# A change to a kernel

A Trainium2 kernel in raw Bass. Each change is traced through the code before it is run; then its result is given, and at the end why.

## The inputs

From the reference program:

~~~python
D_MODEL = 1024
BATCH = 1
SEQ = 256
DEPTH = 1
DEC_BATCH = 8
DEC_SEQ = 4
PAST_LEN = 2048
PAGE_SIZE = 128
D_PLE = 256
EPS = 1e-6
CONV_W = 4
W_LRU = D_MODEL
LRU_BLOCKS = 8
LRU_BW = W_LRU // LRU_BLOCKS
LRU_C = 8.0
D_INNER = 2 * D_MODEL
SSD_HEADDIM = 64
SSD_HEADS = D_INNER // SSD_HEADDIM
SSD_GROUPS = 8
SSD_HPG = SSD_HEADS // SSD_GROUPS
SSD_STATE = 128
SSD_GN = SSD_GROUPS * SSD_STATE
SSD_CONV_DIM = D_INNER + 2 * SSD_GN
SSD_CHUNK = 128
IN_COLS = 2 * W_LRU + D_INNER + SSD_CONV_DIM + SSD_HEADS + 2 * D_MODEL
N_EGROUPS = 4
EXP_PER_GROUP = 4
N_EXPERTS = N_EGROUPS * EXP_PER_GROUP
TOP_K = 2
D_FF_E = 512
kernel_name = 'hybrid_rglru_ssd_hmoe_step'
~~~

The reference program's inputs, by name, type and shape:

~~~text
x_prompt: float32 [1, 256, 1024]
x_sample: float32 [8, 4, 1024]
state_lru_h: float32 [1, 8, 1024]
state_lru_conv: float32 [1, 8, 3, 1024]
state_ssd: float32 [1, 8, 32, 64, 128]
state_ssd_conv: float32 [1, 8, 3, 4096]
p_prompt: float32 [1, 1, 256, 256]
p_sample: float32 [1, 8, 4, 256]
g_mix: float32 [1, 1024]
w_in: float32 [1, 1024, 10272]
lru_conv_w: float32 [1, 4, 1024]
lru_conv_b: float32 [1, 1024]
lru_wa: float32 [1, 8, 128, 128]
lru_ba: float32 [1, 1024]
lru_wx: float32 [1, 8, 128, 128]
lru_bx: float32 [1, 1024]
lru_lambda: float32 [1, 1024]
ssd_conv_w: float32 [1, 4, 4096]
ssd_conv_b: float32 [1, 4096]
ssd_dt_bias: float32 [1, 32]
ssd_A_log: float32 [1, 32]
ssd_D: float32 [1, 32]
ssd_norm_g: float32 [1, 2048]
w_br_lru: float32 [1, 1024, 1024]
w_br_ssd: float32 [1, 2048, 1024]
w_out: float32 [1, 1024, 1024]
g_ffn: float32 [1, 1024]
w_router_g: float32 [1, 1024, 4]
b_router_g: float32 [1, 4]
w_router_e: float32 [1, 1024, 16]
b_router_e: float32 [1, 16]
w1: float32 [1, 16, 1024, 512]
w3: float32 [1, 16, 1024, 512]
w2: float32 [1, 16, 512, 1024]
w_ple_proj: float32 [1, 256, 1024]
g_ple: float32 [1, 1024]
g_ple_gate: float32 [1, 1024]
w_ple_gate: float32 [1, 1024, 1024]
g_final: float32 [1024]
~~~

## The kernel

This version passes the check below. Parts that the changes do not touch are left out, as marked.

~~~python
from contextlib import ExitStack
import numpy as np
import concourse.bass as bass
from concourse import mybir
F32 = mybir.dt.float32
F32R = mybir.dt.float32r
I32 = mybir.dt.int32
ALU = mybir.AluOpType
ACT = mybir.ActivationFunctionType
AX = mybir.AxisListType
ds = bass.ds
P = 128
D = 1024
KC = D // P
NP = 256
NB, NT = 8, 4
NS = NB * NT
T = NP + NS
QC = 2
TOK = [(0, P), (P, P), (NP, NS)]
G = 8
H = 32
PAD = 3 + NP + NB * (3 + NT)
SMP = 3 + NP
CVW = PAD - 3
EPS = 1e-6
NE, NEG, EPG, FF = 16, 4, 4, 512
FC = FF // P
S = 64
XSTEPS = (2 * T - 1) // S
CPE = -(-T // S)
TB = 96
TK = [(0, TB), (TB, TB), (2 * TB, TB)]
BT = 4
SB = BT * S
LS = 2 * BT
NPR = 6
RING = 2 * NPR
O_LRU, O_LGATE, O_Z, O_XS = 0, 1024, 2048, 4096
O_B, O_C, O_DT, O_GA, O_GB = 6144, 7168, 8192, 8224, 9248
IN_COLS = 10272
C_SW, C_SB, C_LW, C_NG, C_GMIX, C_GFFN, C_GPLE, C_GPG, C_GFIN, C_LB, C_BA, C_BX, C_LAM, C_END = (
    0, 128, 160, 192, 208, 216, 224, 232, 240, 248, 256, 264, 272, 280)
K_ID, K_TRI, K_NEG, K_TRIS, K_NEGS, K_BM, K_TIE, K_ONE = 0, 128, 256, 384, 416, 448, 456, 460
K_IOTA = 588
K_ER, K_DR, K_LT, K_ROW = (K_IOTA + SB + 16 * i for i in range(4))
K_THR = K_ROW + 1
K_END = K_THR + CPE - 1
# ... lines 49 to 61 left out
    c[:, K_ER:K_ER + NE] = S * np.arange(NE) - 1
    c[:, K_DR:K_DR + NE] = (NE - 1) * S - S * np.arange(NE)
    c[:, K_LT:K_LT + 16] = (np.arange(4)[None, :] < np.arange(4)[:, None]).ravel()
    c[:, K_ROW] = np.arange(P) % S
    c[:, K_THR:K_END] = S * np.arange(1, CPE)
    return c
class Signal:
    def __init__(self, sem, per=0, credit=0):
        self.sem, self.per, self.credit = sem, per, credit
    def at(self, g, k):
        return g * self.per + (k + self.credit)
class Chain:
    def __init__(self, eng, sem):
        self.eng, self.sem, self.base, self.k, self.g, self.per = eng, sem, 0, 0, 0, 0
    def enter(self, g, per):
        self.base += self.k
        self.g, self.per, self.k = g, per, 0
    def enter_second(self, g, per):
        self.enter(g, per)
        self.base -= per
    def peel(self, g):
        self.g, self.k = g, 0
    def leave(self, steps):
        assert self.k <= self.per, (self.k, self.per)
        self.base += (steps - 1) * self.per + self.k
        self.g, self.per, self.k = 0, 0, 0
    def __call__(self, ins):
        self.k += 1
        ins.then_inc(self.sem, 1)
        self.eng.wait_ge(self.sem, self.g * self.per + (self.base + self.k))
    def tell(self, ins, sig, k):
        ins.then_inc(sig.sem, 1)
        self.eng.wait_ge(sig.sem, sig.at(self.g, k))
    def step(self, ins, steps, name):
        ins.then_inc(steps.sem, 1)
        self.eng.wait_ge(steps.sem, steps.at(name))
class Steps:
    def __init__(self, sem, names):
        self.sem, self.names = sem, list(names)
    def at(self, name):
        return self.names.index(name) + 1
def build(nc, a):
    with ExitStack() as ctx:
        def sb(name, shape):
            return ctx.enter_context(nc.sbuf_tensor(name, shape, F32))
        def sem(name):
            return ctx.enter_context(nc.semaphore(name))
        def sig(name, per=0, credit=0):
            return Signal(sem(name), per, credit)
        bank = [ctx.enter_context(nc.psum_tensor(f"bank{i}", [P, 512], F32)) for i in range(8)]
        bP, bT, bCB, bCU, bY, bYO = bank[0:2], bank[2], bank[3], bank[4], bank[5:7], bank[7]
        NSLOT = 12
        mixer, moe = ExitStack(), ExitStack()
        def sbm(name, shape):
            return mixer.enter_context(nc.sbuf_tensor(name, shape, F32))
        def sbe(name, shape, dt=F32):
            return moe.enter_context(nc.sbuf_tensor(name, shape, dt))
        wb = sb("wb", [P, 6, KC, P])
        wr = sb("wr", [P, KC, 20])
        cst = sb("cst", [P, K_END])
        par = sb("par", [P, C_END])
        xT = sb("xT", [P, KC, T])
        over_hT = ExitStack()
        hT = over_hT.enter_context(nc.sbuf_tensor("hT", [P, KC, T], F32))
        over_hT.close()
        hTR = ctx.enter_context(nc.sbuf_tensor("hTR", [P, KC, T], F32R))
# ... lines 128 to 138 left out
        TT = sb("TT", [P, T])
# ... lines 140 to 142 left out
        steps = ctx.enter_context(nc.sbuf_tensor("steps", [1, NE + XSTEPS + 1], I32))
        whi = [mixer.enter_context(nc.sbuf_tensor(f"whi{i}", [P, D], F32R)) for i in range(2)]
        wlo = [mixer.enter_context(nc.sbuf_tensor(f"wlo{i}", [P, D], F32R)) for i in range(2)]
        over_arena = ExitStack()
        arena = over_arena.enter_context(nc.sbuf_tensor("arena", [P, 7616], F32))
        over_arena.close()
        arenaR = mixer.enter_context(nc.sbuf_tensor("arenaR", [P, 7616], F32R))
# ... lines 150 to 152 left out
        h_hi = mixer.enter_context(nc.sbuf_tensor("h_hi", [P, KC, T], F32R))
        h_lo = mixer.enter_context(nc.sbuf_tensor("h_lo", [P, KC, T], F32R))
# ... lines 155 to 158 left out
        TM = sbm("TM", [P, 3, 3, H])
        cumT = sbm("cumT", [H, T])
        pads = [sbm(f"pad{i}", [P, PAD]) for i in range(5)]
        cv = [sbm(f"cv{i}", [P, PAD]) for i in range(2)]
        xbc = [sbm(f"xbc{i}", [P, T + 2 * NS * (i < 3)]) for i in range(4)]
        zs = sbm("zs", [P, 2, T])
# ... lines 165 to 173 left out
        br_lo = smalls.enter_context(nc.sbuf_tensor("br_lo", [P, 24, T], F32R))
# ... lines 175 to 183 left out
        AB = sbe("AB", [P, 2, 3])
# ... lines 185 to 191 left out
        br_hi = halves.enter_context(nc.sbuf_tensor("br_hi", [P, 24, T], F32R))
# ... lines 193 to 207 left out
        def wblk(s_):
            return wb[:, s_] if s_ < 6 else wb2[:, (s_ - 4) % 6]
        def wflat(s_):
            return wblk(s_).rearrange("p a b -> p (a b)")
        def wpair(m):
            if m < 3:
                return wb[:, 2 * m:2 * m + 2].rearrange("p u a b -> p (u a b)")
            if m < NPR:
                at = (2 * m - 4) % 6
                return wb2[:, at:at + 2].rearrange("p u a b -> p (u a b)")
            return (wb3a[:, m - NPR] if m < 8 else wb3[:, m - 8]).rearrange("p u a b -> p (u a b)")
# ... lines 219 to 253 left out
        XB = [0, 1, 2, 4, 5, 6, 7, 0]
        EB = [0, 1, 2, 4, 5, 6]
        R4 = [bT, bCB, bCU, bYO]
        bX, bG, bGT, bE = bank[0], bank[2], bank[3], bank[4]
        BACK = [bank[1], bank[5], bank[6], bank[7]]
        BR = UP = [(bP[0], bP[1]), (bY[0], bY[1])]
        BR_LO = [0, 4, 5, 1, 2, 3]
        def rv(o, n, pat=None, **kw):
            w = rt[:, o:o + n]
            return w.rearrange(pat, **kw) if pat else w
# ... lines 264 to 268 left out
        r_sl, r_ov = (rv(828 + 48 * i, 48, "p (c e) -> p c e", c=3) for i in range(2))
        r_pr = r_gt[:, 0:96].rearrange("p (i c e) -> p i c e", i=2, c=3)
        r_le = rt[0:1, 180:180 + XSTEPS * NE].rearrange("p (s e) -> p s e", s=XSTEPS)
        r_st = rt[0:1, 420:420 + XSTEPS]
        landed = [sem(f"landed{s}") for s in range(NSLOT)]
        used = [sem(f"used{s}") for s in range(NSLOT)]
        nload = [0] * NSLOT
        ncons = [0] * NSLOT
        d_cst, d_x, d_par, d_row, d_small, d_wdt, d_wr = (
            sem("d_cst"), sem("d_x"), sem("d_par"), sem("d_row"), sem("d_small"), sem("d_wdt"), sem("d_wr"))
        d_plr = sem("d_plr")
        d_out = sem("d_out")
        gate_landed = sem("gate_landed")
        sin_landed, state_out = sem("sin_landed"), sem("state_out")
        pe_pro = Steps(sem("pe_pro"), [f"x{k}" for k in range(KC)] + ["par", "hist", "rms", "dt", "atok", "cum", "tm"])
        act_pro = Steps(sem("act_pro"), [f"sq{k}" for k in range(KC)] + ["rs", "A"] + [f"hh{k}" for k in range(KC)] + ["z", "ln", "dte"])
        dve_pro = Steps(sem("dve_pro"), [f"x{k}" for k in range(KC)] + ["par", "hist"] + [f"hT{k}" for k in range(KC)]
                        + ["hl", "ax", "u", "soft", "aT", "atok", "cum", "dteT", "tm"])
        dve_ch, act_ch, pool_ch = sem("dve_ch"), sem("act_ch"), sem("pool_ch")
        w_large, w_small = sig("w_large", 10), sig("w_small", 10)
        projected = sig("projected", 10, 2)
        proj_free = sig("proj_free", 10, 2)
        pad_hist = sig("pad_hist", 5)
        conv_done = sig("conv_done", 5, 5)
        stashed = sig("stashed", 5, 5)
        silu_done = sig("silu_done", 4, 4)
        y_done = sig("y_done", 1, 1)
        T_ready, T_free = sig("T_ready", 9), sig("T_free", 9, 1)
        CU_ready, CU_free = sig("CU_ready", 6, 3), sig("CU_free", 6, 1)
        CB_ready, CB_free = sig("CB_ready", 2), sig("CB_free", 1, 1)
        Y_ready, Y_free = sig("Y_ready", 3), sig("Y_free", 3, 1)
        YO_ready, YO_free = sig("YO_ready", 1, 1), sig("YO_free", 1, 1)
        diff_ready = sig("diff_ready", 2)
        dg_ready = sig("dg_ready", 1)
        SN = [(bCU, CU_ready, CU_free, 5), (bT, T_ready, T_free, 9), (bCU, CU_ready, CU_free, 6), (bY[0], Y_ready, Y_free, 3)]
        masked = sig("masked", 3)
        decay_ready = sig("decay_ready", 3)
        W_ready = sig("W_ready", 3)
        xdte_ready = sig("xdte_ready", 3)
        bm_ready = sig("bm_ready", 1)
        stack_hi, stack_lo = sig("stack_hi", 2), sig("stack_lo", 2)
        sdec_ready = sig("sdec_ready", 2)
        lru_act = sig("lru_act", 1)
        m2_ready = sig("m2_ready", 1)
        m_ready = sig("m_ready", 1)
        gelu_ready = sig("gelu_ready", 1)
        lru_tail = sig("lru_tail", 1, 1)
# ... lines 316 to 342 left out
        LAST = [bank[i] for i in (0, 5, 6, 7, 2, 3, 1, 4)]
        GB = [bank[0], bank[5]]
        OUT = [bank[i] for i in (7, 2, 3, 1, 4, 6)]
# ... lines 346 to 370 left out
        BLOCKS = [(O_XS, 256), (O_XS + 128, 256), (O_B, 128), (O_C, 128), (O_LRU, 128),
                  (O_Z, 256), (O_Z + 128, 256), (O_LGATE, 128), (O_GA, 128), (O_GB, 128)]
        def branch_blocks(eng, split):
            with eng.Fori(0, 3) as i:
                for s in range(6):
                    split(i, s, (s + 2) % 6)
            for s in range(4):
                split(3, s, s + 2)
# ... lines 379 to 402 left out
            def load(s, dst, src):
                if nload[s] > 0:
                    sp_.wait_ge(used[s], nload[s])
                eng.dma_start(dst, src).then_inc(landed[s], 16)
                nload[s] += 1
# ... lines 408 to 441 left out
            def branch(j, o, free):
                for s, src in ((o, w_lru[:, :, ds(j * P, P)]), (o + 1, w_ssd[:, 0:8, ds(j * P, P)]),
                               (o + 2, w_ssd[:, 8:16, ds(j * P, P)])):
                    free(s)
                    eng.dma_start(wblk(s), src).then_inc(landed[s], 16)
            def last_step(s):
                if s < 5:
                    sp_.wait_ge(w_small.sem, w_small.at(G, s - 4))
# ... lines 450 to 461 left out
                def split_before(s):
                    sp_.wait_ge(b_small.sem, b_small.at(i, s + 1 - 6))
# ... lines 464 to 475 left out
            def expert_pair(i, e):
                if i < 4:
                    w, h = (w1, w3)[i % 2], i // 2
                    return w[e, :, 4 * h:4 * h + 4, :]
                return w2[e, :, 2 * (i - 4):2 * (i - 4) + 2, :]
            def pair_load(m, src):
                n = src.shape[1]
                eng.dma_start(wpair(m).rearrange("p (k f) -> p k f", k=n), src).then_inc(w_land[m], 16)
# ... lines 484 to 494 left out
            def pair_free(q, j, i):
                sp_.wait_ge(w_free.sem, w_free.at(q, 4 * j + (i // 2 + 1 if i < 4 else i - 1)))
# ... lines 497 to 527 left out
        def _(pool):
# ... lines 529 to 533 left out
            with pool.Fori(0, G) as g:
                ch.enter(g, 5)
                for i, (src, at) in enumerate(((cstS, 2 * g), (cstS, 2 * g + 1), (cstS, g + 16), (cstS, g + 24), (cstL, g))):
                    pool.wait_ge(conv_done.sem, g * 5 + (i + 1))
                    pool.wait_ge(stashed.sem, g * 5 + (i + 1))
                    v = pads[i][:, SMP:PAD].rearrange("p (b r) -> p b r", r=7)[:, :, 0:3]
                    ch.tell(eng.tensor_copy(v, src[:, :, ds(at, 1)].rearrange("p (b r) o -> p b (r o)", r=3)), pad_hist, i + 1)
                pool.wait_ge(CU_ready.sem, CU_ready.at(g, -3))
                ch.tell(eng.tensor_tensor(Dg, cumS.bitcast(F32).unsqueeze(1).to_broadcast([2 * H, 4, T]),
                                          eye2[:, ds(g * 4, 4)].unsqueeze(2).to_broadcast([2 * H, 4, T]), ALU.mult), dg_ready, 1)
                for i, (dst, at) in enumerate(((stS, 2 * g), (stS, 2 * g + 1), (stS, g + 16), (stS, g + 24), (stL, g))):
                    pool.wait_ge(proj_free.sem, proj_free.at(g, i + 1))
                    ch(eng.tensor_copy(dst[:, 0:3, ds(at, 1)].rearrange("p r o -> p (r o)"), pads[i][:, NP:NP + 3]))
                    v = pads[i][:, SMP:PAD].rearrange("p (b r) -> p b r", r=7)[:, :, 4:7]
                    ch.tell(eng.tensor_copy(dst[:, 3:27, ds(at, 1)].rearrange("p (b r) o -> p b (r o)", r=3), v), stashed, i + 1)
                for c, (t0, n) in enumerate(TOK):
# ... lines 550 to 585 left out
        def _(act):
# ... lines 587 to 597 left out
            act.wait_ge(pe_pro.sem, pe_pro.at("rms"))
            ch(act_f(rsP[:], bCB[:, 0:T], ACT.Ln, bias=EPS, scale=1.0 / D))
            ch.step(act_f(rsP[:], rsP[:], ACT.Exp, scale=-0.5), act_pro, "rs")
            act.wait_ge(d_small, 48)
            ch.step(act_f(Acol, hc[:, 1:2], ACT.Exp), act_pro, "A")
# ... lines 603 to 605 left out
            def large(g, b):
                act.wait_ge(landed[b % 10 % 5], g * 32 + 16 * (1 + b // 5))
                act_f(whi[b % 2][:], wflat(b % 10 % 5), ACT.Copy).then_inc(w_large.sem, 1)
            large(0, 0)
            large(0, 1)
            act.sem_inc(proj_free.sem, 2)
            act.wait_ge(dve_pro.sem, dve_pro.at("ax"))
            ch.step(act_f(sp[2], sp[1], ACT.Exp, scale=-1.0), act_pro, "z")
            act.wait_ge(dve_pro.sem, dve_pro.at("u"))
            ch.step(act_f(sp[4], sp[3], ACT.Ln), act_pro, "ln")
            act.wait_ge(dve_pro.sem, dve_pro.at("dteT"))
            ch.step(act_f(dteT, dteT, ACT.Exp), act_pro, "dte")
            act.sem_inc(silu_done.sem, 4)
            act.sem_inc(T_free.sem, 1)
            act.sem_inc(CB_free.sem, 1)
            def samples(v):
                return v.rearrange("p (b t) -> p b t", t=NT)
            def new_tokens(v, r0):
                return v[:, SMP:PAD].rearrange("p (b r) -> p b r", r=7)[:, :, r0:r0 + NT]
            def evac(g, i):
                act.wait_ge(projected.sem, projected.at(g, i + 1))
                large(g, i + 2)
                n = i % 10
                act.wait_ge(conv_done.sem, conv_done.at(g, i + 1 - 5 if i < 10 else n + 1))
                act.wait_ge(stashed.sem, stashed.at(g, i + 1 - 5 if i < 10 else n + 1))
                ch(act_f(pads[n][:, 3:SMP], bP[n % 2][:, 0:NP], ACT.Copy))
                ch.tell(act_f(new_tokens(pads[n], 3), samples(bP[n % 2][:, NP:T]), ACT.Copy), proj_free, i + 1)
            def root(g):
                act_f(rsg, rsg, ACT.Sqrt, bias=EPS, scale=1.0 / 256).then_inc(rs_ready.sem, 1)
            def group(g, first, last):
                def silu(i):
                    act.wait_ge(conv_done.sem, conv_done.at(g, i + 1))
                    ch(act_f(xbc[i][:, 0:NP], cv[i % 2][:, 0:NP], ACT.Silu))
                    if i < 3:
                        ch.tell(act_f(xbc[i][:, NP:NP + 3 * NS].rearrange("p (r b t) -> p r b t", r=3, t=NT),
                                      new_tokens(cv[i % 2], 0).unsqueeze(1).to_broadcast([P, 3, NB, NT]), ACT.Silu), silu_done, i + 1)
                    else:
                        ch.tell(act_f(samples(xbc[i][:, NP:T]), new_tokens(cv[i % 2], 0), ACT.Silu), silu_done, i + 1)
                def decay(c):
                    act.wait_ge(masked.sem, masked.at(g, c + 1))
                    t = tw[:, c, :] if c < 2 else tws[:]
                    ch.tell(act_f(t, t, ACT.Exp), decay_ready, c + 1)
                def raw(i, dst):
                    act.wait_ge(projected.sem, projected.at(g, i + 1))
                    large(g, i + 2)
                    ch.tell(act_f(dst, bP[i % 2][:, 0:T], ACT.Copy), proj_free, i + 1)
                def from_T(k, dst, n):
                    act.wait_ge(T_ready.sem, T_ready.at(g, k))
                    ch.tell(act_f(dst, bT[:, 0:n], ACT.Copy), T_free, k)
                act.wait_ge(YO_ready.sem, YO_ready.at(g, 0))
                act.wait_ge(y_done.sem, y_done.at(g, 0))
# ... lines 657 to 663 left out
                for j in range(2):
                    act.wait_ge(projected.sem, projected.at(g, 6 + j))
                    large(g, 7 + j)
                    if j == 0:
                        act.wait_ge(lru_tail.sem, lru_tail.at(g, 0))
                    ch.tell(act_f(zs[:, j, :], bP[(5 + j) % 2][:, 0:T], ACT.Silu), proj_free, 6 + j)
                act.wait_ge(Y_ready.sem, Y_ready.at(g, 1))
                ch(act_f(rr[:], bY[0][:, 0:T], ACT.Sigmoid, bias=par[:, ds(g + C_BA, 1)]))
                ch.tell(act_f(ii[:], bY[1][:, 0:T], ACT.Sigmoid, bias=par[:, ds(g + C_BX, 1)]), Y_free, 1)
                ch(act_f(TT[:], rr[:], ACT.Tanh, scale=kc2[:, 1, ds(g, 1)]))
                ch.tell(act_f(aS[:], rr[:], ACT.Exp, scale=kc2[:, 0, ds(g, 1)]), lru_act, 1)
                def decay_rows(c):
                    n = TOK[c][1]
                    act.wait_ge(diff_ready.sem, diff_ready.at(g, c))
                    for h in range(2):
                        p = slice(64 * h, 64 * h + 64)
                        ins = act_f(ex[p, :, P * (c - 1):P * (c - 1) + n],
                                    bCU[p, 0:4 * n].rearrange("p (j h q) -> p j h q", j=2, h=2)[:, :, h, :], ACT.Exp)
                    ch.tell(ins, CU_free, c + 1)
# ... lines 683 to 704 left out
                ch.tell(act_f(gl[:], gl[:], ACT.Gelu_apprx_tanh), gelu_ready, 1)
                ch(act_f(cv[1][:, 0:1], cv[1][:, 1:2], ACT.Silu))
                act.wait_ge(y_done.sem, y_done.at(g, 1))
                ch.tell(act_f(tw[:, :, 0:T], yb[:, ds(2 * g, 2), :], ACT.Square), sq_ready, 1)
# ... lines 709 to 713 left out
            evac(0, 1)
            ch.enter(0, 12)
            group(0, True, False)
            with act.Fori(1, G - 1) as g:
                ch.enter_second(g, 12)
                group(g, False, False)
            ch.peel(G - 1)
# ... lines 721 to 730 left out
            def branch_large(i, s, slot):
                act.wait_ge(landed[slot], i * 16 + 16 * (2 * G * (slot < 5) + (s + 2) // 6 + 1))
                act.wait_ge(b_done.sem, b_done.at(i, s + 1))
                act_f(whi[s % 2][:], wflat(slot), ACT.Copy).then_inc(b_large.sem, 1)
            branch_blocks(act, branch_large)
            act.wait_ge(gates_ready, 2)
            def square_x2(j):
                act.wait_ge(dve_mid.sem, dve_mid.at(f"x2_{j}"))
                ch.step(act_f(sq[:, j, :], xT[:, j, :], ACT.Square, scale=1.0 / 32), act_mid, f"sqf{j}")
            square_x2(0)
            square_x2(1)
# ... lines 742 to 757 left out
            act.wait_ge(pe_mid.sem, pe_mid.at("route"))
            ch.step(act_f(rsF[0:TB], bY[0][0:TB, 60:63], ACT.Sqrt, bias=EPS), act_mid, "rsq")
            act.wait_ge(dve_mid.sem, dve_mid.at("rsF"))
            def hi(i):
                c, hf = i // 2, i % 2
                act.wait_ge(pe_mid.sem, pe_mid.at(f"ht{i}"))
                ch.step(act_f(htok[:, c, 512 * hf:512 * hf + 512], R4[i % 4][0:TB, :], ACT.Identity, scale=rsF[0:TB, c:c + 1]), act_mid, f"hi{i}")
            for i in range(4):
                hi(i)
# ... lines 767 to 774 left out
            def x_out(u, n, b, dst):
                act.wait_ge(gathered.sem, n)
                act_f(dst[:, 2 * u:2 * u + 2, :].rearrange("p k s -> p (k s)"), b[:, :], ACT.Copy).then_inc(x_ready.sem, 1)
            for i in range(BT):
                x_out(i, i + 1, X0[i], xq[0])
            act.wait_ge(pe_mid.sem, pe_mid.at("erms"))
            ch(act_f(rs2, bank[6][:, 0:T], ACT.Ln, bias=EPS, scale=1.0 / D))
            ch.step(act_f(rs2, rs2, ACT.Exp, scale=-0.5), act_mid, "ers")
            act.wait_ge(pe_mid.sem, pe_mid.at("wrow"))
            ch(act_f(WABrow[:, 0, :], bank[7][:, 0:T], ACT.Copy))
# ... lines 785 to 798 left out
            for j in X3:
                act.wait_ge(dve_end.sem, dve_end.at(f"x3_{j}"))
                ch.step(act_f(sq[:, j, :], xT[:, j, :], ACT.Square, scale=1.0 / 32), act_end, f"sg{j}")
            ch(act_f(gl[:, 0:1], ones[:, 0:1], ACT.Ln))
            act.wait_ge(pe_end.sem, pe_end.at("grms"))
            ch(act_f(rs, bank[6][:, 0:T], ACT.Ln, bias=EPS))
            ch.step(act_f(rs, rs, ACT.Exp, scale=-0.5), act_end, "grs")
            def square_x4(j):
                act.wait_ge(dve_end.sem, dve_end.at(f"x4_{j}"))
                ch.step(act_f(sq[:, j, :], xT[:, j, :], ACT.Square, scale=1.0 / 32), act_end, f"sy{j}")
            for j in range(8):
                if j >= 1:
# ... lines 811 to 815 left out
            act.wait_ge(pe_end.sem, pe_end.at("yrms"))
            ch(act_f(rsy[:, 0:2], bank[0][:, T:T + 2], ACT.Sqrt, bias=EPS))
            ch.step(act_f(rsy[0:NS, 2:3], bank[0][0:NS, T + 2:T + 3], ACT.Sqrt, bias=EPS), act_end, "yrt")
            act.wait_ge(dve_end.sem, dve_end.at("yrs"))
            for c, (t0, n) in enumerate(TOK):
                ch.step(act_f(yrow[0:n, c, 0:512], OUT[2 * c][0:n, :], ACT.Identity, scale=rsy[0:n, c:c + 1]), act_end, f"out{2 * c}")
        @block.vector
        def _(dve):
            v = nc.vector
            ch = Chain(dve, dve_ch)
            for k in range(KC):
                dve.wait_ge(pe_pro.sem, pe_pro.at(f"x{k}"))
                v.tensor_copy(xT[:, k, :], bank[XB[k]][:, 0:T]).then_inc(dve_pro.sem, 1)
            dve.wait_ge(pe_pro.sem, pe_pro.at("par"))
            ch.step(v.tensor_copy(par[:], bank[4][:, 0:C_END]), dve_pro, "par")
            for i in range(5):
                ch(v.memset(pads[i][:, 0:3], 0.0))
            ch(v.memset(sp[0], 0.0))
            dve.wait_ge(pe_pro.sem, pe_pro.at("hist"))
# ... lines 835 to 839 left out
            def norm(dst, src, col, r, steps, name):
                for k in range(KC):
                    v.scalar_tensor_tensor(out=dst[:, k, :], in0=src[:, k, :], scalar=par[:, col + k:col + k + 1],
                                           in1=r, op0=ALU.mult, op1=ALU.mult).then_inc(steps.sem, 1)
                assert steps.at(f"{name}{KC - 1}") == steps.at(f"{name}0") + KC - 1
            dve.wait_ge(act_pro.sem, act_pro.at("rs"))
            norm(ya, xT, C_GMIX, rsP[:], dve_pro, "hT")
# ... lines 847 to 850 left out
            def small(g, b):
                s = b % 10 % 5
                dve.wait_ge(w_large.sem, w_large.at(g, b + 1))
                v.tensor_tensor(wlo[b % 2][:], wflat(s), whi[b % 2][:].bitcast(F32), ALU.subtract).then_inc(w_small.sem, 1)
# ... lines 855 to 858 left out
            ch(v.tensor_scalar(sp[0][0:H, 0:T], bank[4][0:H, 0:T], hc[:, 0:1], None, ALU.add))
            ch(v.tensor_scalar(sp[0][:, T:T + 8], par[:, C_LAM:C_LAM + 8], -1.0, None, ALU.mult))
            ch.step(v.scalar_tensor_tensor(out=sp[1], in0=sp[0], scalar=-1.0, in1=sp[0], op0=ALU.mult, op1=ALU.max), dve_pro, "ax")
            dve.wait_ge(act_pro.sem, act_pro.at("z"))
# ... lines 863 to 884 left out
            ct = cumT[:, NP:T].rearrange("p (b t) -> p b t", t=NT)
            ch.step(v.tensor_tensor(dteT[:, NP:T].rearrange("p (b t) -> p b t", t=NT), ct[:, :, NT - 1:NT].to_broadcast([H, NB, NT]),
                                    ct, ALU.subtract), dve_pro, "dteT")
            ch(v.tensor_copy(cumS, bank[6][0:2 * H, 0:T]))
            ch(v.tensor_tensor(cumS[H:2 * H, :], bank[6][H:2 * H, 0:T], cumS[H:2 * H, :].bitcast(F32), ALU.subtract))
            ch(v.tensor_copy(oneR, cst[0:2 * H, K_ONE:K_ONE + P]))
            ch(v.tensor_copy(eye2[0:H], ident[0:H, 0:H]))
            ch(v.tensor_copy(eye2[H:2 * H], ident[H:2 * H, H:2 * H]))
            dve.wait_ge(pe_pro.sem, pe_pro.at("tm"))
            tmb = bank[7][:, 0:9 * H].rearrange("p (k c h) -> p k c h", k=3, c=3)
            ch(v.tensor_copy(TM[:, :, 0:2, :].rearrange("p k c h -> p k (c h)"), tmb[:, :, 0:2, :].rearrange("p k c h -> p k (c h)")))
            ch.step(v.tensor_copy(TM[0:3 * NS, :, 2, :], tmb[0:3 * NS, :, 2, :]), dve_pro, "tm")
            dve.sem_inc(conv_done.sem, 5)
            dve.sem_inc(y_done.sem, 1)
            dve.sem_inc(CU_free.sem, 1)
            dve.sem_inc(Y_free.sem, 1)
            dve.sem_inc(YO_free.sem, 1)
            dve.sem_inc(lru_tail.sem, 1)
            def new_tokens(w):
                return w[:, SMP:PAD].rearrange("p (b r) -> p b r", r=7)[:, :, 0:NT]
            def samples(w):
                return w.rearrange("p (b t) -> p b t", t=NT)
            def conv(g, i, wcol, stride, bcol, at, n=0):
                dve.wait_ge(proj_free.sem, proj_free.at(g, i + 1 + 10 * n))
                dve.wait_ge(pad_hist.sem, pad_hist.at(g, i + 1 + 5 * n))
                dve.wait_ge(silu_done.sem, silu_done.at(g, i - 1 + 4 * n))
                x, y = pads[i], cv[i % 2]
                w = lambda k: par[:, ds(at + (wcol + k * stride), 1)]
                ch(v.tensor_scalar(y[:, 0:CVW], x[:, 0:CVW], w(0), par[:, ds(at + bcol, 1)], ALU.mult, ALU.add))
                for k in (1, 2):
                    ch(v.scalar_tensor_tensor(out=y[:, 0:CVW], in0=x[:, k:k + CVW], scalar=w(k), in1=y[:, 0:CVW],
                                              op0=ALU.mult, op1=ALU.add))
                if i < 4:
                    ch.tell(v.scalar_tensor_tensor(out=y[:, 0:CVW], in0=x[:, 3:3 + CVW], scalar=w(3), in1=y[:, 0:CVW],
                                                   op0=ALU.mult, op1=ALU.add), conv_done, i + 1 + 5 * n)
                else:
                    ch(v.scalar_tensor_tensor(out=u[:, 0:NP], in0=x[:, 3:3 + NP], scalar=w(3), in1=y[:, 0:NP],
                                              op0=ALU.mult, op1=ALU.add))
                    xs_ = x[:, SMP:PAD].rearrange("p (b r) -> p b r", r=7)[:, :, 3:7]
                    ch.tell(v.scalar_tensor_tensor(out=samples(u[:, NP:T]), in0=xs_, scalar=w(3), in1=new_tokens(y),
                                                   op0=ALU.mult, op1=ALU.add), conv_done, i + 1 + 5 * n)
            small(0, 2)
            conv(0, 0, C_SW, 32, C_SB, 0)
            small(0, 3)
            def norm_rows(g):
                dve.wait_ge(rs_ready.sem, rs_ready.at(g, 0))
                ch(v.reciprocal(rsg, rsg))
                for j in range(2):
                    t = yb[:, ds(2 * g + (j - 2), 1), :].rearrange("p o t -> p (o t)")
                    ch(v.scalar_tensor_tensor(out=t, in0=t, scalar=par[:, ds(2 * g + (C_NG + j - 2), 1)], in1=rsg,
                                              op0=ALU.mult, op1=ALU.mult))
            def group(g, first, last):
                def tokens(c):
                    n = TOK[c][1] if c < 2 else 3 * NS
                    dve.wait_ge(T_ready.sem, T_ready.at(g, c + 1))
                    ch(v.tensor_tensor(xdt[0:n, c, :].rearrange("p (h e) -> p h e", h=4), bT[0:n, 0:256].rearrange("p (h e) -> p h e", h=4),
                                       TM[0:n, 0, c, ds(g * 4, 4)].unsqueeze(2).to_broadcast([n, 4, 64]), ALU.mult))
                    ch.tell(v.tensor_copy(btok[0:n, c, :], bT[0:n, 256:384]), T_free, c + 1)
                def diff(c):
                    n = TOK[c][1]
                    t = tw[:, c, :] if c < 2 else tws[:]
                    dve.wait_ge(CU_ready.sem, CU_ready.at(g, c + 1))
                    ins = v.tensor_tensor(t.rearrange("p (h q) -> p h q", h=4), bCU[0:n, 0:4 * n].rearrange("p (h q) -> p h q", h=4),
                                          TM[0:n, 1, c, ds(g * 4, 4)].unsqueeze(2).to_broadcast([n, 4, n]), ALU.subtract)
                    ch.tell(ins, CU_free, 1) if c == 0 else ch.tell(ins, diff_ready, c)
                def weights(c):
                    t0, n = TOK[c]
                    t = tw[:, c, :] if c < 2 else tws[:]
                    dve.wait_ge(decay_ready.sem, decay_ready.at(g, c + 1))
                    dve.wait_ge(CB_ready.sem, CB_ready.at(g, 1))
                    t4 = t.rearrange("p (h q) -> p h q", h=4)
                    ch.tell(v.tensor_tensor(t4, t4, bCB[0:n, t0:t0 + n].unsqueeze(1).to_broadcast([n, 4, n]), ALU.mult), W_ready, c + 1)
                conv(g, 1, C_SW, 32, C_SB, 2 * g + 1)
                small(g, 4)
                conv(g, 2, C_SW, 32, C_SB, g + 16)
                small(g, 5)
                conv(g, 3, C_SW, 32, C_SB, g + 24)
                small(g, 6)
                conv(g, 4, C_LW, 8, C_LB, g)
                small(g, 7)
                tokens(0)
# ... lines 966 to 999 left out
                def new_states(k):
                    j, hf = k // 2, k % 2
                    b, ready, free, n = SN[k]
                    dve.wait_ge(ready.sem, ready.at(g, n))
                    dve.wait_ge(sdec_ready.sem, sdec_ready.at(g, j + 1))
                    t = Snew[:, j, 4 * hf:4 * hf + 4, :].rearrange("p b n -> p (b n)")
                    ch.tell(v.tensor_tensor(t, t, b[:, :], ALU.add), free, n)
# ... lines 1007 to 1011 left out
                h0 = h0T[:, :, ds(g, 1)].rearrange("p b o -> p (b o)")
                ch(v.tensor_tensor(rr[:, 0:NB], aS[:, NP:T:NT], h0, ALU.mult))
                ch(v.tensor_tensor(ii[:, NP:T:NT], ii[:, NP:T:NT], rr[:, 0:NB], ALU.add))
                ch(v.memset(aS[:, 0:1], 0.0))
                ch(v.memset(aS[:, NP:T:NT], 0.0))
                ch(v.tensor_tensor_scan(rr[:], aS[:], ii[:], 0.0, ALU.mult, ALU.add))
                dve.wait_ge(YO_ready.sem, YO_ready.at(g, 1))
                ch.tell(v.tensor_tensor(yot, bYO[:, 0:320].rearrange("p (j t) -> p j t", j=2), ex[:], ALU.mult), YO_free, 1)
                ch(v.tensor_tensor(yb[:, ds(2 * g, 2), P:T], yb[:, ds(2 * g, 2), P:T], yot, ALU.add))
                dve.wait_ge(proj_free.sem, proj_free.at(g, 7))
                ch.tell(v.tensor_tensor(yb[:, ds(2 * g, 2), :], yb[:, ds(2 * g, 2), :], zs[:], ALU.mult), y_done, 1)
                if not last:
                    small(g, 12)
                new_states(1)
                new_states(2)
                new_states(3)
                ch(v.tensor_copy(hfin[:, 0:1, ds(g, 1)].rearrange("p b o -> p (b o)"), rr[:, NP - 1:NP]))
                ch(v.tensor_copy(hfin[:, 1:9, ds(g, 1)].rearrange("p b o -> p (b o)"), rr[:, NP + NT - 1:T:NT]))
                if not last:
                    conv(g, 0, C_SW, 32, C_SB, 2 * g + 2, n=1)
                    small(g, 13)
                dve.wait_ge(gelu_ready.sem, gelu_ready.at(g, 1))
                ch.tell(v.tensor_tensor(ya[:, ds(g, 1), :].rearrange("p o t -> p (o t)"), rr[:], gl[:], ALU.mult), lru_tail, 1)
            ch.enter(0, 38)
            group(0, True, False)
            with dve.Fori(1, G - 1) as g:
                ch.enter_second(g, 38)
                group(g, False, False)
            ch.peel(G - 1)
            group(G - 1, False, True)
            norm_rows(G)
            dve.sem_inc(lru_tail.sem, 1)
            ch.leave(G)
            dve.sem_inc(b_small.sem, 6 + 2)
            dve.sem_inc(br_done.sem, 2)
            for t in range(6):
                y = (ya[:, 4 * t:4 * t + 4, :] if t < 2 else yb[:, 4 * t - 8:4 * t - 4, :])
                dve.wait_ge(br_large.sem, br_large.at(0, t + 1))
                if t == 3:
                    dve.wait_ge(state_out, 16 * 3 * G + 1)
                v.tensor_tensor(br_lo[:, 4 * BR_LO[t]:4 * BR_LO[t] + 4, :], y, br_hi[:, 4 * t:4 * t + 4, :].bitcast(F32), ALU.subtract).then_inc(br_small.sem, 1)
            def branch_step(i, n):
                def branch_small(s):
                    dve.wait_ge(b_large.sem, b_large.at(i, s + 3))
                    slot = (s + 2) % 6
                    v.tensor_tensor(wlo[s % 2][:], wflat(slot), whi[s % 2][:].bitcast(F32), ALU.subtract).then_inc(b_small.sem, 1)
                for s in range(3):
                    branch_small(s)
                if n == 6:
                    merge(i, 0)
# ... lines 1062 to 1066 left out
            def merge(i, jj):
                dve.wait_ge(gates_ready, 2)
                dve.wait_ge(b_done.sem, b_done.at(i, 3 * jj + 3))
                ch(v.tensor_tensor(u[:], BR[jj][0][:, 0:T], ga[:, ds(2 * i + jj, 1), :].rearrange("p o t -> p (o t)"), ALU.mult))
                ch(v.tensor_tensor(ii[:], BR[jj][1][:, 0:T], gb[:, ds(2 * i + jj, 1), :].rearrange("p o t -> p (o t)"), ALU.mult))
                ch.tell(v.tensor_tensor(mg[:, ds(2 * i + jj, 1), :].rearrange("p o t -> p (o t)"), u[:], ii[:], ALU.add), br_done, jj + 1)
            with dve.Fori(0, 3) as i:
                ch.enter(i, 4)
                branch_step(i, 6)
            ch.peel(3)
            branch_step(3, 4)
            ch.leave(4)
            def sum_x2(j):
                dve.wait_ge(act_mid.sem, act_mid.at(f"sqf{j}"))
                ins = v.tensor_copy(accf, sq[:, 0, :]) if j == 0 else v.tensor_tensor(accf, accf, sq[:, j, :], ALU.add)
                ch.step(ins, dve_mid, f"acc{j}")
            for j in range(8):
                dve.wait_ge(used[6 + j % 4], 1 + j // 4)
                ch.step(v.tensor_tensor(xT[:, j, :], xT[:, j, :], R4[j % 4][:, 0:T], ALU.add), dve_mid, f"x2_{j}")
                ch.step(v.tensor_scalar(xg[:, j, :], xT[:, j, :], par[:, C_GFFN + j:C_GFFN + j + 1], None, ALU.mult), dve_mid, f"xf{j}")
                if j > 0:
                    sum_x2(j - 1)
# ... lines 1089 to 1129 left out
            def match_slots(last):
                for c in range(3):
                    ch(v.tensor_scalar(eA[:, c, :], iota, AB[0:TB, 0, c:c + 1], None, ALU.is_equal))
                for c in range(3):
                    ch(v.scalar_tensor_tensor(out=pick[:, c, :], in0=iota, scalar=AB[0:TB, 1, c:c + 1], in1=eA[:, c, :],
                                              op0=ALU.is_equal, op1=ALU.add))
                last(v.tensor_scalar(AB[0:TB], AB[0:TB], -float(SB), None, ALU.add))
# ... lines 1137 to 1158 left out
            for k in range(KC):
                ch(v.scalar_tensor_tensor(out=eT[:, k, :], in0=eT[:, k, :], scalar=par[:, C_GPLE + k:C_GPLE + k + 1],
                                          in1=rs2, op0=ALU.mult, op1=ALU.mult))
            dve.wait_ge(act_mid.sem, act_mid.at("wrow"))
            dve.wait_ge(gathered.sem, BT)
            match_slots(lambda ins: ch.tell(ins, picked, 1))
            with dve.Fori(0, n_loops) as q:
                ch.enter(q, 3 * LS + 6 * 2)
                for j in range(LS):
                    for p in range(4):
# ... lines 1169 to 1186 left out
            for p in range(4):
# ... lines 1188 to 1191 left out
                for h in range(2):
                    j = p + 4 * h
                    v.tensor_scalar(hT[:, j, :], xT[:, j, :], par[:, C_GPG + j:C_GPG + j + 1], None, ALU.mult).then_inc(dve_end.sem, 1)
            dve.wait_ge(act_end.sem, act_end.at("grs"))
            def gate_in(j):
                dve.wait_ge(gate_done, j + 1)
                if j >= 2:
                    dve.wait_ge(act_end.sem, act_end.at(f"sig{j - 2}"))
                ch.step(v.tensor_tensor(gt[j % 2], GB[j % 2][:, 0:T], rs, ALU.mult), dve_end, f"t{j}")
            def gate_out(j):
                dve.wait_ge(act_end.sem, act_end.at(f"sig{j}"))
                ch(v.tensor_tensor(sgu, sg[j % 2], eT[:, j, :], ALU.mult))
                ch.step(v.tensor_tensor(xT[:, j, :], xT[:, j, :], sgu, ALU.add), dve_end, f"x4_{j}")
                ch.step(v.tensor_scalar(xg[:, j, :], xT[:, j, :], par[:, C_GFIN + j:C_GFIN + j + 1], None, ALU.mult), dve_end, f"xg{j}")
            def gate_sum(j):
                dve.wait_ge(act_end.sem, act_end.at(f"sy{j}"))
                ins = v.tensor_copy(accy, sq[:, 0, :]) if j == 0 else v.tensor_tensor(accy, accy, sq[:, j, :], ALU.add)
                ch.step(ins, dve_end, f"acc{j}")
# ... lines 1210 to 1222 left out
        def _(pe):
# ... lines 1224 to 1245 left out
            def rms(b, src, steps, names, order=range(KC)):
                for n, k in enumerate(order):
                    if names:
                        pe.wait_ge(names[0].sem, names[0].at(f"{names[1]}{k}"))
                    ins = mm(b[:, 0:T], ones, src[:, k, :], start=(n == 0), stop=(n == KC - 1))
                ins.then_inc(steps.sem, 1)
# ... lines 1252 to 1257 left out
            def proj(g, i):
                pe.wait_ge(w_small.sem, w_small.at(g, i + 1))
                pe.wait_ge(proj_free.sem, proj_free.at(g, i - 1))
                for k in range(KC):
                    hi, lo = (t[i % 2][:, k * P:(k + 1) * P] for t in (whi, wlo))
                    mm(bP[i % 2][:, 0:T], hi, h_hi[:, k, :], start=(k == 0), stop=False)
                    mm(bP[i % 2][:, 0:T], hi, h_lo[:, k, :], start=False, stop=False)
                    ins = mm(bP[i % 2][:, 0:T], lo, h_hi[:, k, :], start=False, stop=(k == KC - 1))
                ins.then_inc(projected.sem, 1)
# ... lines 1267 to 1292 left out
            def group(g, last):
                def token_major(c):
                    t0, n = TOK[c]
                    pe.wait_ge(T_free.sem, T_free.at(g, c))
                    for i in range(3):
                        if c < 2:
                            ins = tr(bT[0:n, i * P:(i + 1) * P], xbc[i][:, t0:t0 + n], ident)
                        else:
                            ins = tr(bT[0:3 * NS, i * P:(i + 1) * P], xbc[i][:, t0:t0 + 3 * NS], ident)
                    ins.then_inc(T_ready.sem, 1)
                def cum_rows(c):
                    t0, n = TOK[c]
                    pe.wait_ge(CU_free.sem, CU_free.at(g, c))
                    mm(bCU[:, 0:4 * n].rearrange("p (h q) -> p h q", h=4), oneR, Dg[:, :, t0:t0 + n],
                       start=True, stop=True).then_inc(CU_ready.sem, 1)
                def y_diag(c):
                    t0, n = TOK[c]
                    pe.wait_ge(W_ready.sem, W_ready.at(g, c + 1))
                    w = (tw[:, c, :] if c < 2 else tws[:]).rearrange("p (h q) -> p h q", h=4)
                    for j in range(2):
                        for h in range(2):
                            ins = mm(bY[j][64 * h:64 * h + 64, t0:t0 + n], xdt[0:n, c, (2 * j + h) * 64:(2 * j + h + 1) * 64],
                                     w[:, 2 * j + h, :], start=True, stop=True)
                    return ins
                def state_T(j, hf):
                    k = 5 + 2 * j + hf
                    if j == 0 and hf == 0:
                        pe.wait_ge(sin_landed, g * 32 + 32)
                    pe.wait_ge(T_free.sem, T_free.at(g, k - 1))
                    for b in range(4):
                        ins = tr(bT[:, b * P:(b + 1) * P], Sin[:, j, 4 * hf + b, :], ident)
                    ins.then_inc(T_ready.sem, 1)
                def y_state(j):
                    pe.wait_ge(T_free.sem, T_free.at(g, 6 + 2 * j))
                    for b in range(NB):
                        ins = mm(bYO[:, j * 160 + P + NT * b:j * 160 + P + NT * b + NT], sT[:, b, :],
                                 xbc[3][:, NP + NT * b:NP + NT * b + NT], start=True, stop=True)
                    return ins
                def new_states(k):
                    j, hf = k // 2, k % 2
                    b, ready, free, n = SN[k]
                    pe.wait_ge(free.sem, free.at(g, n - 1))
                    mm(b[:, :], xS[:, j * P:(j + 1) * P], Bm[:, 4 * hf:4 * hf + 4, :].rearrange("p b n -> p (b n)"),
                       start=True, stop=True).then_inc(ready.sem, 1)
                for i in range(2, 6):
                    proj(g, i)
                pe.wait_ge(silu_done.sem, silu_done.at(g, 4))
                pe.wait_ge(CB_free.sem, CB_free.at(g, 0))
                for c, (t0, n) in enumerate(TOK):
# ... lines 1342 to 1347 left out
                pe.wait_ge(gate_landed, g * 32 + 32)
                pe.wait_ge(conv_done.sem, conv_done.at(g, 5))
                pe.wait_ge(Y_free.sem, Y_free.at(g, 0))
                mm(bY[0][:, 0:T], wg[:, 0, :], u[:], start=True, stop=True)
# ... lines 1352 to 1423 left out
            def route(j):
                pe.wait_ge(dve_mid.sem, dve_mid.at(f"xf{j}"))
                for c, (t0, n) in enumerate(TK):
                    mm(bY[0][0:n, 20 * c:20 * c + 20], xg[:, j, t0:t0 + n], wr[:, j, :], start=False, stop=False)
# ... lines 1428 to 1463 left out
            def tokens_T(i):
                c, hf = i // 2, i % 2
                t0, n = TK[c]
                for k in range(4):
                    ins = tr(R4[i % 4][0:n, k * P:(k + 1) * P], xg[:, 4 * hf + k, t0:t0 + n], ident)
                ins.then_inc(pe_mid.sem, 1)
# ... lines 1470 to 1490 left out
            def gather(k, b):
                for c in range(3):
                    ins = mm(b[:, SB * (k % 2):SB * (k % 2) + SB], htok[:, c, k * P:(k + 1) * P], pick[:, c, :],
                             start=(c == 0), stop=(c == 2))
                return ins
            def put_back(p, banks):
                for h in range(2):
                    r = slice(S * h, S * h + S)
                    ins = mm(banks[h][:, 0:T], y_sb[r, p * P:(p + 1) * P], back_now[r, :], start=True, stop=True)
                ins.then_inc(cmb_ready.sem, 1)
# ... lines 1501 to 1571 left out
            def gate(j):
                if j % 2 == 0:
                    pe.wait_ge(w_land[j // 2], n_loops * (8 * LS) + 16)
                if j >= 2:
                    pe.wait_ge(dve_end.sem, dve_end.at(f"t{j - 2}"))
                w = wpair(j // 2).rearrange("p (k c) -> p k c", k=KC)[:, :, (j % 2) * P:(j % 2 + 1) * P]
                for n, k in enumerate(X3):
                    if j == 0:
                        pe.wait_ge(dve_end.sem, dve_end.at(f"hg{k}"))
                    ins = mm(GB[j % 2][:, 0:T], w[:, k, :], hT[:, k, :], start=(n == 0), stop=(n == KC - 1))
                ins.then_inc(gate_done, 1)
            def rows_out(j):
                pe.wait_ge(dve_end.sem, dve_end.at(f"xg{j}"))
                for c, (t0, n) in enumerate(TOK):
                    tr(OUT[2 * c + j // 4][0:n, (j % 4) * P:(j % 4 + 1) * P], xg[:, j, t0:t0 + n], ident)
# ... lines 1587 to 1596 left out
_INS = ["x_prompt", "x_sample", "state_lru_h", "state_lru_conv", "state_ssd", "state_ssd_conv", "p_prompt", "p_sample",
# ... lines 1598 to 1601 left out
_OUTS = [("y_prompt", (1, NP, D)), ("y_sample", (NB, NT, D)), ("new_lru_h_p", (1, 1, D)), ("new_lru_conv_p", (1, 1, 3, D)),
         ("new_ssd_p", (1, 1, H, 64, P)), ("new_ssd_conv_p", (1, 1, 3, 4096)), ("new_lru_h_s", (1, NB, D)),
         ("new_lru_conv_s", (1, NB, 3, D)), ("new_ssd_s", (1, NB, H, 64, P)), ("new_ssd_conv_s", (1, NB, 3, 4096))]
def kernel(**inputs):
# ... lines 1606 to 1611 left out
    for name in _INS + ["constants"]:
        x = constants() if name == "constants" else _np.ascontiguousarray(inputs[name])
        arrays[f"in_{name}"] = x
        aps[name] = nc.dram_tensor(f"in_{name}", x.shape, _mybir.dt.from_np(x.dtype), kind="ExternalInput").ap()
    for name, shape in _OUTS:
        aps[name] = nc.dram_tensor(f"out_{name}", shape, _mybir.dt.float32, kind="ExternalOutput").ap()
# ... lines 1618 to 1621 left out
~~~

## The check

Each version is built for the chip and then run in the instruction-level simulator with its race detector on. The run must end, and the outputs must be finite and agree with the reference within bounds. A version can fail by a data race, a semaphore race, a deadlock, NaN or inf, wrong values, a read of memory that it has not written, or a refusal by the build. The simulator fills memory that was never written with NaN and refuses most reads of bytes that still belong to an earlier tile.

## Change 1, to the kernel above

~~~diff
--- before.py
+++ after.py
@@ -289,6 +289,7 @@
         projected = sig("projected", 10, 2)
         proj_free = sig("proj_free", 10, 2)
         pad_hist = sig("pad_hist", 5)
+        tap_ready = sig("tap_ready", 5)
         conv_done = sig("conv_done", 5, 5)
         stashed = sig("stashed", 5, 5)
         silu_done = sig("silu_done", 4, 4)
@@ -630,6 +631,14 @@
                 act.wait_ge(stashed.sem, stashed.at(g, i + 1 - 5 if i < 10 else n + 1))
                 ch(act_f(pads[n][:, 3:SMP], bP[n % 2][:, 0:NP], ACT.Copy))
                 ch.tell(act_f(new_tokens(pads[n], 3), samples(bP[n % 2][:, NP:T]), ACT.Copy), proj_free, i + 1)
+                r = i // 10
+                act.wait_ge(pad_hist.sem, pad_hist.at(g, n + 1 + 5 * r))
+                if n == 0:
+                    act.wait_ge(conv_done.sem, conv_done.at(g, 5 * r))
+                at, wcol, bcol = ((2 * g + 2 * r + n, C_SW, C_SB), (2 * g + 2 * r + n, C_SW, C_SB), (g + r + 16, C_SW, C_SB),
+                                  (g + r + 24, C_SW, C_SB), (g + r, C_LW, C_LB))[n]
+                act_f(cv[n % 2][:, 0:CVW], pads[n][:, 0:CVW], ACT.Identity, scale=par[:, ds(at + wcol, 1)],
+                      bias=par[:, ds(at + bcol, 1)]).then_inc(tap_ready.sem, 1)
             def root(g):
                 act_f(rsg, rsg, ACT.Sqrt, bias=EPS, scale=1.0 / 256).then_inc(rs_ready.sem, 1)
             def group(g, first, last):
@@ -905,12 +914,9 @@
             def samples(w):
                 return w.rearrange("p (b t) -> p b t", t=NT)
             def conv(g, i, wcol, stride, bcol, at, n=0):
-                dve.wait_ge(proj_free.sem, proj_free.at(g, i + 1 + 10 * n))
-                dve.wait_ge(pad_hist.sem, pad_hist.at(g, i + 1 + 5 * n))
-                dve.wait_ge(silu_done.sem, silu_done.at(g, i - 1 + 4 * n))
+                dve.wait_ge(tap_ready.sem, tap_ready.at(g, i + 1 + 5 * n))
                 x, y = pads[i], cv[i % 2]
                 w = lambda k: par[:, ds(at + (wcol + k * stride), 1)]
-                ch(v.tensor_scalar(y[:, 0:CVW], x[:, 0:CVW], w(0), par[:, ds(at + bcol, 1)], ALU.mult, ALU.add))
                 for k in (1, 2):
                     ch(v.scalar_tensor_tensor(out=y[:, 0:CVW], in0=x[:, k:k + CVW], scalar=w(k), in1=y[:, 0:CVW],
                                               op0=ALU.mult, op1=ALU.add))
~~~

### Trace

**Step 1. The diff, hunk by hunk.**
- Hunk 1 adds `tap_ready = sig("tap_ready", 5)`: one new semaphore, per 5, credit 0.
- Hunk 2 extends ACT's `evac(g, i)`. It adds a wait on `pad_hist`, a wait on `conv_done` when `n == 0`, and one Identity activation from `pads[n]` to `cv[n % 2]` that increments `tap_ready`.
- Hunk 3 changes DVE's `conv`. Three waits (`proj_free`, `pad_hist`, `silu_done`) become one on `tap_ready`. The first-tap `tensor_scalar`, wrapped in `ch(...)`, goes away.
- No hunk touches `ch.enter(0, 38)`, `ch.enter_second(g, 38)` on DVE, or the 12 on ACT.

**Step 2. Are the tap's operands and indices right?**
`act_f(cv..., ACT.Identity, scale=par[...], bias=par[...])` computes func(scale*in + bias), which matches mult then add. Per the Trainium skill's ScalarE page, scale and bias may be per-partition pointer operands. All operands are fp32 in SBUF.

Indices for r = 0: n=0 gives 2g, n=1 gives 2g+1, n=2 gives g+16, n=3 gives g+24 and n=4 gives g with `C_LW`, `C_LB`. The printed `conv` calls use the same values. For r = 1, n=0 gives 2g+2, the value `conv(g, 0, ..., 2 * g + 2, n=1)` passes; n=1 gives 2g+3 = 2(g+1)+1. The columns agree.

**Step 3. Do the tap_ready values agree?**
The increments come one per evac, in the order n = 0,1,2,3,4,0,... `conv(0,0)` waits 1. `conv(g,1)` waits 5g+2, so 2 at g=0, 17 at g=3 and 37 at g=7. `conv(g,0,n=1)` waits 5g+6, which equals 5(g+1)+1. Only ACT increments it. The values line up.

**Step 4. Are the tap's input bytes written and ordered?**
PAD = 3+256+56 = 315 and CVW = 312. Columns 0:3 come from DVE's `v.memset(pads[i][:, 0:3], 0.0)`, which precedes `dve.sem_inc(conv_done.sem, 5)` with chain waits between. ACT waits on `conv_done` before its copy. Columns 3:SMP and the new tokens come from ACT's two copies, each followed by its own wait through `ch` and `ch.tell`. The sample histories come from Pool, closed by the new `act.wait_ge(pad_hist.sem, pad_hist.at(g, n + 1 + 5 * r))`. Pool's next overwrite of the histories waits on `conv_done`, which follows the taps.

**Step 5. Is cv free when the tap writes it?**
For n = 0 the last reader of `cv[0]` is DVE's `conv(...4)`. The added wait is `conv_done.at(g, 5*r)`: 5 at g=0, r=0 (the credit), and 5g+10 at r=1, which is conv 4 of group g. That closes it.

For n = 2, 3, 4 the reader is `silu(n-2)` on ACT. It is ordered only if it stands before `evac(g, n)` in ACT's program. Those lines (657 to 663) are left out, so this remains open. For n = 1 the previous `silu(3)` is in the prior group.

**Step 6. Could the dummy activation spoil a tap?**
`ch(act_f(cv[1][:, 0:1], cv[1][:, 1:2], ACT.Silu))` writes `cv[1]` late in ACT's group. If `evac(g, 11)` came before it, column 0 of the next tap would be lost. In the passing code DVE's next `conv(g+1, 1)` writes `cv[1]` after waiting on `proj_free` of that evac. `gelu_ready` is signalled before the dummy, so it does not order it. The evidence is that the evac follows the dummy, though its call is in left-out lines.

**Step 7. Can the earlier pad_hist wait block ACT?**
`evac(g, 10)` now waits for 5(g+1)+1, so Pool must have left its group-g body. Much of that body (550 to 585) is left out, and so is the call's place. A cycle can neither be shown nor excluded.

**Step 8. What went with the removed DVE instruction?**
The removed line was `ch(v.tensor_scalar(...))`. `Chain.__call__` does `self.k += 1`, increments `dve_ch` and waits for `self.g * self.per + (self.base + self.k)`. The remaining last-tap calls use `ch.tell`, which changes neither k nor `dve_ch`, except for one `ch` call in conv 4. So each conv now adds one fewer increment to `dve_ch`.

Convs per middle group: `conv(g,1)`, `conv(g,2)`, `conv(g,3)`, `conv(g,4)` and `conv(g,0,n=1)`, which is five. The new code therefore makes five fewer increments per middle group while `per` remains 38.

**Step 9. Is 38 the true count of the old code, or is there slack?**
Let n be the old middle-group count and k0 the value accumulated through group 0. `enter_second` gives a wait of g*38 + (k0 - 38) + k. At g=1 that is k0 + k, which is exact whatever n is. At g=2, k=1 it is k0 + 39, while the semaphore holds k0 + n + 1. The old code ended, so n is at least 38.

Printed old calls include 3 for each of the convs to slots 0..3, 4 for conv 4, 3 in `tokens`, and the scan section. Much of the rest of `group` is left out. An upper bound comes from `leave`, which asserts `self.k <= self.per` for the last group. The only printed `ch` calls it skips are the 3 of `conv(g,0,n=1)`, so n is at most about 41. After the change a middle group gives n - 5, at most 36, and 33 for the exact value of 38. No slack covers five.

**Step 10. Run the new code by hand.**
Group 0 sets k0' from actual calls, because `enter_second` adds the counted `self.k`; the prologue's removed call is likewise counted truthfully. In group 1 the waits are k0'+1 up to k0'+33, and all are met. At g=2, k=1, the semaphore after the instruction is k0'+34. The wait is 2*38 + k0' - 38 + 1 = k0'+39.

DVE is the issuer of `dve_ch` increments through this Chain and is itself stopped at the wait, so the missing five never come. ACT, PE and Pool then stop on `conv_done`, `w_small`, `T_free` and others.

The build does not catch it: `leave` asserts only k <= per, and a smaller k passes. ACT's 12 is unaffected, since the tap uses a bare `then_inc`.

**Step 11. Weighing.**
The stale `per` of 38 on DVE stops the engine in the second trip of the Fori on every schedule. The `cv` reuse order for n = 2..4 and the Pool dependence are only possible faults resting on left-out lines; the second would also be a hang. The forecast is a hang on `dve_ch` at group 2, with no earlier fault shown by the printed lines.

Verdict before the run: it deadlocks (chance of passing: 3 in 100).

### Result

The version deadlocked.

~~~text
DeadlockException: Deadlock detected!
simulate(): machine quiescent with 6 timeline(s) still parked — deadlock:
  Core 0: DVE waits for an instruction of its own.
  The program has branches, so an instruction said to be still to come may never run.
  Core 0: DVE is stuck at I-6557 (FusedRegOps, just before kernel.py:921): dve_ch (Sem139) is 95 and must be >= 100. DVE I-2609 (TensorScalarPtr, kernel.py:921) adds 1 on each pass of its loop, and DVE is stuck in that loop at I-6557; 164 more instructions would add to it.
  Core 0: PL is stuck at I-947 (RegisterAlu, just before kernel.py:547): proj_free (Sem145) is 25 and must be >= 26. ACT I-1370 (Activation, kernel.py:633) adds 1 on each pass of its loop, and ACT is stuck in that loop at I-1389; 17 more instructions would add to it.
  Core 0: ACT is stuck at I-1389 (Activation, kernel.py:647): conv_done (Sem148) is 16 and must be >= 17. DVE I-2633 (TensorScalarPtr, kernel.py:924) adds 1 on each pass of its loop, and DVE is stuck in that loop at I-6557; 8 more instructions would add to it.
  Core 0: PE is stuck at I-4410 (EventSemaphore, just before kernel.py:1269): w_small (Sem143) is 24 and must be >= 25. DVE I-2648 (TensorTensor, kernel.py:863) adds 1 on each pass of its loop, and DVE is stuck in that loop at I-6557; 17 more instructions would add to it.
  Core 0: SP is stuck at I-6465 (FusedRegOps, just before kernel.py:436): w_small (Sem143) is 24 and must be >= 25. DVE I-2648 (TensorTensor, kernel.py:863) adds 1 on each pass of its loop, and DVE is stuck in that loop at I-6557; 17 more instructions would add to it.
~~~

## Trying a fix

Step 8 found this fault. At line 921 dve_ch is 95 and must be >= 100: the five increments removed per middle group, with 38 still charged. The period must be 33; norm_rows(G) needs counting after leave, or the last group likely reaches 34.

~~~diff
--- before.py
+++ after.py
@@ -1039,14 +1039,14 @@
                 dve.wait_ge(gelu_ready.sem, gelu_ready.at(g, 1))
                 ch.tell(v.tensor_tensor(ya[:, ds(g, 1), :].rearrange("p o t -> p (o t)"), rr[:], gl[:], ALU.mult), lru_tail, 1)
-            ch.enter(0, 38)
+            ch.enter(0, 33)
             group(0, True, False)
             with dve.Fori(1, G - 1) as g:
-                ch.enter_second(g, 38)
+                ch.enter_second(g, 33)
                 group(g, False, False)
             ch.peel(G - 1)
             group(G - 1, False, True)
+            ch.leave(G)
             norm_rows(G)
             dve.sem_inc(lru_tail.sem, 1)
-            ch.leave(G)
             dve.sem_inc(b_small.sem, 6 + 2)
             dve.sem_inc(br_done.sem, 2)
~~~

With 33, the wait at group 2 becomes 66 + 61 - 33 + 1 = 95, the value reached. After leave, the three norm_rows calls count from the settled base, and the branch enter adds them, so the assertion stays intact. Group 1 already ran with the new taps without a reported race. What remains is a hidden fault in the later groups or tail, or a slightly different value from Identity. Chance of passing: 88 in 100.

The patched version passed the check.

The run confirms the period of 33 and shows no hidden fault in the later groups or the tail; the patched version was not run on a chip. The patch cures the fault, gives up no overlap and no part of the change, and keeps the assert in `leave`. That `leave` "needs" to precede `norm_rows(G)` was not tested alone: the 34 counts the last group on printed calls and takes its left-out ones to match a middle group's.

## Why change 1 failed

The rule comes from `Chain` in the code: the wait stride of a loop must equal the increments made per trip. Before the change the `tensor_scalar` of `conv` went through `ch(...)`, so a middle group's increments matched the stride. The tap on ACT raises `tap_ready` only and puts nothing back. A chip executing these waits would also hang, since no other increment is coming (not run).

The trace in hindsight. The forecast of a hang at group 2 was right, and steps 8 and 10 decided it.

The bounds of step 9, "n is at most about 41" and "at most 36", hold but are loose. It omitted the three `ch` calls of `norm_rows(G)`, which the failing version makes before `ch.leave(G)`. They offset the three that the last group skips, so on the printed calls the bounds are 38 and 33. Its "3 in `tokens`" is false as a count of printed calls: `tokens` makes one `ch` call, and only the call `tokens(0)` is printed.

Step 10's "T_free" is not among the reported waits: PE is parked on `w_small`, Pool on `proj_free`.

Steps 5 to 7 rested on left-out lines. The patched version keeps the same taps and waits, so its clean run settles the doubts on `cv` reuse, the dummy activation and the `pad_hist` wait for the simulator only.

To carry over. When a change adds, removes or moves an instruction that raises a counted semaphore inside a loop, recount the increments per trip and compare them with the stride of the waits. Run the second loop trip by hand, because here the first is exact for any stride.
